# A change to a kernel

A Trainium2 kernel in raw Bass. Each change is traced through the code before it is run; then its result is given, and at the end why.

## The inputs

From the reference program:

~~~python
D_MODEL = 1024
BATCH = 1
SEQ = 256
DEPTH = 2
N_EVEN = (DEPTH + 1) // 2
N_ODD = DEPTH // 2
NORM_EPS = 1e-6
SSD_HEAD_DIM = 64
SSD_HEADS = 16
SSD_GROUPS = 2
SSD_HEADS_PER_GROUP = SSD_HEADS // SSD_GROUPS
SSD_STATE = 128
SSD_CHUNK = 128
CONV_WIDTH = 4
D_SSM = SSD_HEADS * SSD_HEAD_DIM
CONV_DIM = D_SSM + 2 * SSD_GROUPS * SSD_STATE
GLA_HEADS = 4
GLA_KEY_DIM = D_MODEL // 2
GLA_VAL_DIM = D_MODEL
GLA_HEAD_K = GLA_KEY_DIM // GLA_HEADS
GLA_HEAD_V = GLA_VAL_DIM // GLA_HEADS
GLA_GATE_RANK = 16
GLA_GATE_NORM = 16.0
GLA_CHUNK = 64
IN_SIZES = (D_SSM, CONV_DIM, SSD_HEADS, GLA_KEY_DIM, GLA_KEY_DIM, GLA_VAL_DIM, GLA_VAL_DIM, GLA_GATE_RANK)
IN_COLS = sum(IN_SIZES)
MIX_WIDTH = D_SSM + GLA_VAL_DIM
MLA_HEADS = 16
MLA_NOPE = 64
MLA_ROPE = 32
MLA_V = 64
MLA_Q_RANK = 384
MLA_KV_RANK = 256
ROPE_THETA = 10000.0
ATTN_BLOCK = 128
FFN_HIDDEN = -(-(8 * D_MODEL) // (3 * 256)) * 256
N_RET_HEADS = 4
RET_HEAD_DIM = 128
RET_WIDTH = N_RET_HEADS * RET_HEAD_DIM
def setup_inputs(seed=0):
    out = dict(first_inputs(seed))
    for name, value in second_inputs(seed + 1).items():
        if name != "x":
            out[name + "_2"] = value
    return out
def setup_inputs(seed=0):
    import zlib
    import numpy as np
    out = dict(_drawn_inputs(seed))
    spreads = {}
    factors = {'ssd_norm': 3.811,
     'gla_gk_b': 2.731,
     'gla_norm': 6.016,
     'mix_norm_odd': 8.0,
     'q_lora_norm': 8.0,
     'kv_lora_norm': 8.0,
     'q_nope_norm': 8.0,
     'q_rope_norm': 8.0,
     'k_nope_norm': 8.0,
     'k_rope_norm': 8.0,
     'ffn_norm': 2.72,
     'ret_norm_g_2': 31.237,
     'pool_scale_2': 22.693,
     'conv_b_pw1_2': 31.591,
     'conv_b_dw_2': 46.308,
     'conv_ln_g_2': 108.736,
     'conv_ln_b_2': 200.0,
     'conv_b_pw2_2': 200.0,
     'mixer_norm_g_2': 2.877,
     'ffn_norm_g_2': 8.0}
    for name, (base, spread) in spreads.items():
        noise = np.random.default_rng([zlib.crc32(name.encode()), seed]).standard_normal(out[name].shape)
        drawn = base * np.exp(spread * noise) if base else spread * noise
        out[name] = jnp.asarray(drawn.astype(out[name].dtype))
    for name, factor in factors.items():
        out[name] = (out[name] * factor).astype(out[name].dtype)
    return out
~~~

## The kernel

This version passes the check below. Parts that the changes do not touch are left out, as marked.

~~~python
from contextlib import ExitStack
import numpy as np
import concourse.bass as bass
from concourse import mybir
F32 = mybir.dt.float32
F32R = mybir.dt.float32r
I32 = mybir.dt.int32
U32 = mybir.dt.uint32
ALU = mybir.AluOpType
ACT = mybir.ActivationFunctionType
AX = mybir.AxisListType.X
P = 128
# ... lines 13 to 16 left out
SLOTS = 12
# ... lines 18 to 34 left out
def weight_plan():
    plan = [("w_in_s", 0, 8, 0, 32)]
    def stationary(w, c0, n):
        return [(w, 0, 8, c0 + 256 * j, 256) for j in range(n // 256)]
# ... lines 39 to 71 left out
CHUNK = chunk_numbers()
# ... lines 73 to 91 left out
    def sig(self, key, *names, by=1):
        n = self.count.get(key, 0) + by
        self.count[key] = n
        for name in names:
            self.value[name] = (self.sems[key], n)
        self.latest[key.split(".")[0]] = (self.sems[key], n)
        return self.sems[key], by
    def at(self, name):
        return self.value.get(name, (None, 0))
# ... lines 101 to 115 left out
    def take(self, name, bank=None, keep=False):
# ... lines 117 to 121 left out
        gone = self.tenant.get(bank)
# ... lines 123 to 129 left out
        self.arena, self.at = arena, 0
# ... lines 131 to 135 left out
def cut(ap, a, b=None):
    if b is None:
        return ap.rearrange("p (a b) -> p a b", a=a)
    return ap.rearrange("p (a b c) -> p a b c", a=a, b=b)
def bc(ap, shape, axis):
    return ap.unsqueeze(axis).to_broadcast(shape)
def f32(ap):
    return ap.bitcast(F32)
class SsdTiles:
    def __init__(self, arena):
# ... lines 146 to 152 left out
        self.S = room(1536, 2, 3)
# ... lines 154 to 162 left out
        self.acc = cut(arena[:, a:a + 3072], 12)
        self.xdt = cut(arena[:, 0:2048], 2)
        (self.dtr, self.nabs, self.u, self.w1, self.lw, self.dm, self.e0, self.dt, self.a, self.ea, self.acol,
         self.eac, self.dec) = [small[:, 32 * i:32 * i + 32] for i in range(13)]
class FfnTiles:
    def __init__(self, arena):
        self.gr, self.ur = arena[:, 0:512], arena[:, 512:1024]
        self.sg = cut(arena[:, 1024:2048], 2)
        self.hh = cut(arena[:, 2048:3072], 2)
        self.dg, self.rb = arena[:, 3072:3328], arena[:, 3328:3584]
        self.rb2 = bc(self.rb, [P, 2, 256], 1)
class MlaTiles:
    def __init__(self, arena):
# ... lines 176 to 191 left out
        self.cos, self.sin = cut(self.c1[:, 256:288], 2), cut(self.c1[:, 288:320], 2)
# ... lines 193 to 222 left out
class ConfTiles:
    def __init__(self, arena):
        room = Room(arena)
        self.rows = room(1024)
        self.up = room(8 * 286, 8)
        self.cv = room(2048, 8)
        self.dn = room(2048, 2)
        self.sg = room(512, 2)
        self.bst = room(24)
# ... lines 232 to 237 stand in the diff
              ("v", 0, 8, 64, 0), ("v", 8, 8, 64, 0)]
MLA_ROUNDS = [x for h in range(0, 16, 4) for x in ((0, h, 4), (1, h, 2), (1, h + 2, 2))]
HEADS_AT = {0: 3, 3: 4, 4: 5, 6: 6, 7: 7}
KV_SLOTS = (8, 9, 10, 11, 0)
def build(nc, d_x, d_ws, d_cols, d_c0, d_c1, d_c2, d_gkw2, d_poolw, d_rows, d_pos, d_diag, d_out):
    ctx = ExitStack()
    with ctx:
        def sb(name, shape, dt=F32):
# ... lines 246 to 249 left out
        both = sb("both", [P, SLOTS, 512], F32R)
        ahi, alo = both[:, :, 0:256], both[:, :, 256:512]
        xt = sb("xt", [P, 2, 1024])
        cols = sb("cols", [P, NCOL])
        c0 = sb("c0", [P, NC0])
        st = sb("st", [P, 256])
# ... lines 256 to 267 left out
        sig, at, last = tally.sig, tally.at, tally.last
        spots = {}
        ssd, ffn, mla, ret, conf = (T(arena) for T in (SsdTiles, FfnTiles, MlaTiles, RetTiles, ConfTiles))
        final_g = arena[:, 6144:7168]
        final_x = cut(arena[:, 4096:6144], 2)
        ones = c0[:, C0["ones"][0]:C0["ones"][0] + 128]
        ident = c0[:, 0:128]
# ... lines 275 to 277 left out
        mhalf = st[:, 128:129]
        eps = c0[:, C0["eps"][0]:C0["eps"][0] + 1]
        sc = 96.0 ** -0.5
        mx, sums = st[:, 32:64], st[:, 64:96]
        def col(name, i=0, n=1, parts=P):
            a = COLS[name][0] + i
            return cols[0:parts, a:a + n]
        def width(n):
            return PLAN[n][2] * PLAN[n][4]
        def bank(name):
            return banks[spots.get(name, 0)]
        def half(c):
            return slice(512 * c, 512 * c + 512)
# ... lines 291 to 301 left out
        def sp_program(e):
            for t in range(2):
                sp_load(e, f"x{t}", xt[:, t, :], d_x[0, t * P:(t + 1) * P, :])
            sp_load(e, "ident", ident, d_c0[:, 0:128])
# ... lines 306 to 341 left out
        def pe_program(e):
            ring = Ring(spots)
            def claim(name, b=None, keep=False):
                b, gone = ring.take(name, b, keep)
                if gone:
                    e.wait_ge(*at(gone))
                return banks[b]
            def weights(n):
                e.wait_ge(*at(f"lo{n}"))
                h, l = split_parts(n)
                return cut(h, PLAN[n][2]), cut(l, PLAN[n][2])
# ... lines 353 to 359 left out
            def stationary(key, n, b, done, first=None, mid=None):
                wh, wl = weights(n)
                for i in range(2):
                    if mid and i == 1:
                        mid()
                    for k in range(8):
                        if n == 1 and i == 0 and k == 4:
                            e.wait_ge(*at("lo1.b"))
                        if first is not None and i == 0:
                            e.wait_ge(*at(f"xlo{first}.{k}"))
                        m = mm3(b[:, 256 * i:256 * i + 256], wh[:, k, 128 * i:128 * i + 128],
                                wl[:, k, 128 * i:128 * i + 128], ahi[:, k, :], alo[:, k, :], k == 0, k == 7)
                m.then_inc(*sig(key, done, f"done{n}"))
            def paired(key, n, names, spot, done, mid=None):
                wh, wl = weights(n)
                for i in range(2):
# ... lines 376 to 378 left out
                    for k in range(8):
                        fs = slice(128 * i, 128 * i + 128)
                        e.matmul(b[:, :], wh[:, k, fs], both[:, k, :], start=k == 0, stop=k == 7,
                                 skip_group_check=True)
                        m = e.matmul(b[:, 256:512], wl[:, k, fs], ahi[:, k, :], start=False, stop=k == 7,
                                     skip_group_check=True)
                    m.then_inc(*sig(key, f"{done}.{i}", *([f"done{n}"] if i else [])))
            def moving(key, n, bs, ncols, k0, done=None, first=None, mid=None, at_k=2):
                wh, wl = weights(n)
# ... lines 388 to 397 left out
                m.then_inc(*sig(key, f"done{n}", *([done] if done else [])))
            def open_out(s):
                return [claim(f"out{s}.{t}{c}", 4 + 2 * t + c) for t in range(2) for c in range(2)]
            def rows_out(key, s, n, bs, slots, ready, first, final, mid=None):
                wh, wl = weights(n)
# ... lines 403 to 413 left out
                m.then_inc(*sig(key, f"done{n}", f"sum{s}.11"))
# ... lines 415 to 425 left out
            def opened(key, n, names, done, s):
                wh, wl = weights(n)
                for k0 in (0, 4):
                    for i in range(2):
# ... lines 430 to 432 left out
                        for k in range(k0, k0 + 4):
                            fs = slice(128 * i, 128 * i + 128)
                            if i == 0:
                                e.wait_ge(*at(f"xlo{s}.{k}"))
                            e.matmul(b[:, :], wh[:, k, fs], both[:, k, :], start=k == 0, stop=k == 7,
                                     skip_group_check=True)
                            m = e.matmul(b[:, 256:512], wl[:, k, fs], ahi[:, k, :], start=False, stop=k == 7,
                                         skip_group_check=True)
                        if k0:
                            m.then_inc(*sig(key, f"{done}.{i}", *([f"done{n}"] if i else [])))
            def turn_x(key, s, src, ready):
                bs = [claim(f"xT{s}.{i}") for i in range(4)]
                for t in range(2):
                    for c in range(2):
                        e.wait_ge(*at(ready(t, c)))
                        for j in range(4 * c, 4 * c + 4):
                            o = 256 * (j % 2) + 128 * t
                            m = tr(bs[j // 2][:, o:o + 128], src[:, t, 128 * j:128 * j + 128])
                            if t == 1 and j % 2:
                                m.then_inc(*sig(key, f"xT{s}.{j // 2}"))
# ... lines 453 to 462 left out
            def ssd_stage():
                key, T = "pe.ssd", ssd
                e.wait_ge(*at("in.ident"))
                turn_x(key, 0, T.zs, lambda t, c: f"ssd.xn{t}{c}")
                def small():
                    b = claim("small")
                    wh, wl = weights(0)
# ... lines 470 to 533 left out
                def states(h):
# ... lines 535 to 544 left out
                    m.then_inc(*sig(key, f"st{h}"))
# ... lines 546 to 592 left out
                for c in range(2):
                    bs = [claim(f"v{c}.{t}") for t in range(2)]
# ... lines 595 to 603 left out
                for c in range(4):
                    bs = [claim(f"gz{c}.{t}") for t in range(2)]
# ... lines 606 to 634 left out
                bs = open_out(0)
# ... lines 636 to 642 left out
            def ffn_stage(f):
                s, key = 2 * f + 1, f"pe.ffn{f}"
                def rstd_rows():
                    b = claim(f"f{f}.rb", 4)
                    e.wait_ge(*at(f"f{f}.dg"))
                    e.matmul(b[:, 0:256], ones, ffn.dg, start=True, stop=True).then_inc(*sig(key, f"f{f}.rbm"))
                following = (lambda: turn_half(("pe.mla", "pe.ret")[f], s + 1, 0)) if f < 2 else None
                for j in range(12):
# ... lines 651 to 657 left out
                    if j == 1:
                        bs = open_out(s)
# ... lines 660 to 664 left out
            def mla_stage():
# ... lines 666 to 668 left out
                bs = [claim(f"dq0.{t}", 2 + t) for t in range(2)]
                moving(key, n0, bs, 512, 0, None, 2, lambda: turn_half(key, 2, 1))
                moving(key, n0 + 1, bs, 512, 4, "dqm0", 2)
                bs = [claim(f"dq1.{t}") for t in range(2)]
                moving(key, n0 + 2, bs, 160, 0, "dqm1", None,
                       lambda: turn_slots(key, "cqT", lambda t, j: T.cq[:, t, 128 * j:128 * j + 128], 3, "dq0.1.gone"), 4)
                def project(bi):
# ... lines 676 to 678 left out
                    wh, wl = weights(n)
                    cc = 512 if bi in (4, 6) else 0
                    for t in range(2):
# ... lines 682 to 689 left out
                        m.then_inc(*sig(key, f"pjm{bi}.{t}", *([f"done{n}"] if fin else [])))
# ... lines 691 to 752 left out
                bs = open_out(2)
# ... lines 754 to 761 left out
            def ret_stage():
# ... lines 763 to 774 left out
                def scores():
                    for t in range(2):
                        b = claim(f"rs{t}")
                        e.wait_ge(*at("rkh1"))
                        for h in range(4):
                            sl = slice(128 * t, 128 * t + 128)
# ... lines 781 to 804 left out
                for i in range(5):
                    bs = [claim(f"rp{i}.{t}", None if i else 2 + t) for t in range(2)]
                    n = CHUNK["ret_w_in", 2 * i]
                    moving(key, n, bs, 512, 0, None, None if i else 4, None if i else lambda: turn_half(key, 4, 1))
# ... lines 809 to 812 left out
                    moving(key, n + 1, bs, 512, 4, f"rpm{i}", 4 if i == 0 else None)
# ... lines 814 to 835 left out
                bs = open_out(4)
                ring.over = (0, 1, 2, 3)
                for j in range(2):
                    rows_out(key, 4, CHUNK["mix_w_out", j], bs, (4 + 2 * j, 5 + 2 * j),
                             (f"plo{2 * j}", f"plo{2 * j + 1}"), j == 0, False)
                turn_slots(key, "roT", lambda t, j: T.q[:, t, 128 * j:128 * j + 128], 4, "ro1")
                for j in range(2):
                    rows_out(key, 4, CHUNK["mix_w_out", 2 + j], bs, (8 + 2 * j, 9 + 2 * j),
                             (f"rlo{2 * j}", f"rlo{2 * j + 1}"), False, j == 1,
                             (lambda: turn_half("pe.ffn2", 5, 0)) if j else None)
# ... lines 846 to 852 stand in the diff
                    b = claim(name, spot)
                    e.wait_ge(*at(f"up{ft}"))
                    for i in range(ON_PE[ft]):
                        n, w = DIAG0[ft] + i, 31 - ON_PE[ft] + i
                        if i == mid:
                            then()
                        if i == 0 or n % 16 == 0:
                            e.wait_ge(*at(f"in.diag{n // 16}"))
                        m = e.matmul(b[:, 0:tokens.stop - tokens.start], T.diag[:, n, :],
                                     T.up[:, ft, w + tokens.start:w + tokens.stop], start=i == 0, stop=w == 30 and ft < 7)
                    if ft < 7:
                        m.then_inc(*sig(key, f"{name}.m"))
                    else:
                        e.wait_ge(*at("sum7"))
                        m = e.matmul(b[:, 0:128], ident, T.part[:, 1, tokens], start=False, stop=True)
# ... lines 868 to 874 left out
                def turn(t, c, spot):
                    b = claim(f"ct{t}{c}", spot)
                    e.wait_ge(*at(f"dn{t}{c}"))
                    for i in range(4):
                        m = tr(b[:, 128 * i:128 * i + 128], T.dn[:, t, 512 * c + 128 * i:512 * c + 128 * i + 128])
                    m.then_inc(*sig(key, f"ctm{t}{c}"))
                def out_part(t, j, bs, mid=None):
                    wh, wl = weights(CHUNK["pw2", j])
                    for c in range(2):
                        if mid and c:
                            mid()
                        for k in range(2):
                            e.wait_ge(*at(f"clo{2 * j + k}.{t}"))
                            m = mm3(bs[c][:, :], ahi[:, 2 * j + k, 128 * t:128 * t + 128],
# ... lines 889 to 896 stand in the diff
                    ring.take(f"acc{ft}", 5 + ft % 3)
                taps(6, "tp6.0", 3, slice(0, 128))
                stats_of(0, 0, 2)
                stats_of(1, 0, 0)
                taps(7, "tp7.0", 1, slice(0, 128))
                taps(6, "tp6.1", 7, slice(128, 256), 8, lambda: stats_of(0, 1, 5))
                taps(7, "tp7.1", 4, slice(128, 256), 10, lambda: turn(0, 0, 3))
                turn(0, 1, 2)
# ... lines 905 to 923 left out
        def act_program(e):
            def hi(n):
# ... lines 926 to 928 left out
                if n not in EARLY and PLACE[n] >= NH:
                    e.wait_ge(*at(f"done{RING[PLACE[n] - NH]}"))
                e.activation(split_parts(n)[0], raw_part(n), ACT.Copy).then_inc(*sig("act.hi", f"hi{n}"))
            def run(key, name, out, a, func, **kw):
                e.activation(out, a, func, **kw).then_inc(*sig(key, *([name] if name else [])))
            def own():
                e.wait_ge(*last("act"))
            def squares(key, s, t, c, spot):
                e.wait_ge(*at(xname(s, t, c)))
                i = 2 * t + c
                run(key, f"sq{s}.{t}{c}", banks[spot][:, :], xt[:, t, half(c)], ACT.Square, accum_out=st[:, i:i + 1])
                if s:
                    tally.value[f"out{s - 1}.{t}{c}.gone"] = at(f"sq{s}.{t}{c}")
            def fill_x(key, s, gname, g0, part=range(4)):
                for i in part:
                    e.wait_ge(*at(f"xT{s}.{i}"))
                    for j in range(2):
                        k = 2 * i + j
                        run(key, f"xhi{s}.{k}", ahi[:, k, :], bank(f"xT{s}.{i}")[:, 256 * j:256 * j + 256], ACT.Copy,
                            scale=col(gname, g0 + k))
            def opening(key, s, gname, g0, n):
                squares(key, s, 0, 0, 4)
                squares(key, s, 1, 0, 6)
                fill_x(key, s, gname, g0, (0, 1))
                hi(n)
                squares(key, s, 0, 1, 5)
                fill_x(key, s, gname, g0, (2, 3))
                squares(key, s, 1, 1, 7)
            def fill(key, turned, slots, names, gains, free=None):
                e.wait_ge(*at(turned))
                if free is not None:
                    e.wait_ge(*at(f"done{free}"))
                for j, slot in enumerate(slots):
                    kw = {} if gains[j] is None else {"scale": gains[j]}
                    run(key, names[j], ahi[:, slot, :], bank(turned)[:, 256 * j:256 * j + 256], ACT.Copy, **kw)
            def ssd_stage():
                key, T = "act.ssd", ssd
                for t in range(2):
                    for c in range(2):
                        squares(key, 0, t, c, 2 * t + c)
                for t in range(2):
                    e.wait_ge(*at(f"r0.{t}"))
                    run(key, f"ssd.xn{t}0", T.zs[:, t, 0:512], xt[:, t, 0:512], ACT.Copy, scale=st[:, 4 + t:5 + t])
                hi(0)
                e.wait_ge(*at("in.cols"))
                fill_x(key, 0, "mix_norm_even", 0)
# ... lines 975 to 990 left out
                for j in range(6):
# ... lines 992 to 997 left out
                    for i in range(2):
                        ft = 2 * j + i
                        run(key, f"acc{ft}", T.acc[:, ft, :], b[:, 256 * i:256 * i + 256], ACT.Identity,
                            scale=col("conv_w", 36 + ft), bias=col("conv_b", ft))
# ... lines 1002 to 1006 left out
                    if j == 2:
# ... lines 1008 to 1010 left out
                        for h in range(4):
                            run(key, f"X{h}", T.X[:, 256 * h:256 * h + 256],
                                bank(f"gk{h // 2}")[:, 256 * (h % 2):256 * (h % 2) + 256], ACT.Identity,
                                bias=col("gk_b", h))
# ... lines 1015 to 1101 left out
            def late_squares(key, s):
                for c in range(2):
                    squares(key, s, 1, c, 6 + c)
            def ffn_stage(f):
                s, key = 2 * f + 1, f"act.ffn{f}"
                def corrections(name, done, out):
                    for i in range(2):
                        e.wait_ge(*at(f"{done}.{i}"))
                        run(key, f"{name}.{i}.fix", out[:, 256 * i:256 * i + 256], bank(f"{name}.{i}")[:, 256:512], ACT.Copy)
                opening(key, s, "ffn_norm" if f < 2 else "ffn_norm_g", 8 * (f % 2), CHUNK[f"up{f}", 0])
                for j in range(12):
                    if j < 11:
# ... lines 1114 to 1131 left out
                        if j >= 2:
                            e.wait_ge(*at(f"done{CHUNK[f'down{f}', j - 2]}"))
# ... lines 1134 to 1143 left out
            def mla_stage():
# ... lines 1145 to 1151 left out
                for t in range(2):
                    e.wait_ge(*at(f"r2.{t}"))
                    run(key, f"dq0.{t}.gone", T.cq[:, t, 0:512], bank(f"dq0.{t}")[:, :], ACT.Copy,
                        scale=st[:, 4 + t:5 + t])
# ... lines 1156 to 1161 left out
                for t in range(2):
                    run(key, f"dq1.{t}.gone", T.cq[:, t, 512:672], bank(f"dq1.{t}")[:, 0:160], ACT.Copy,
                        scale=st[:, 4 + t:5 + t])
# ... lines 1165 to 1192 left out
                def turn_heads(hp):
                    e.wait_ge(*at(f"qT{hp}"))
                    run(key, f"qh{hp}", T.qT[0:96, 2 * hp:2 * hp + 2, :], cut(bank(f"qt{hp}")[0:96, :], 2), ACT.Copy,
                        scale=col("qfull", 0, 1, 96))
                    tally.value[f"qt{hp}.gone"] = at(f"qh{hp}")
                def attend(i):
# ... lines 1199 to 1202 left out
                    for h in range(nh):
                        c = 16 * t + h0 + h
                        run(key, f"exp{i}", S[:, nk * h:nk * h + nk], S[:, nk * h:nk * h + nk], ACT.Exp,
                            bias=mx[:, c:c + 1], accum_out=sums[:, c:c + 1])
                def turn_p(i):
                    if i % 2 == 0:
# ... lines 1209 to 1211 left out
                        run(key, f"cp{i}", T.PT[0], bank(f"P{i}")[:, :], ACT.Copy)
# ... lines 1213 to 1228 left out
                def turn(j):
                    s0 = 8 + (2 * j) % 4
                    fill(key, f"at{j}.0", [s0, s0 + 1], [f"ahi{j}.0", f"ahi{j}.1"], [None, None],
# ... lines 1232 to 1237 left out
            def root(key, i):
# ... lines 1239 to 1241 left out
                run(key, f"root{i}", mla.stats[:, a:a + nh], mla.stats[:, a:a + nh], ACT.Sqrt, scale=1.0 / d, bias=eps)
            def ret_stage():
                key, T = "act.ret", ret
                opening(key, 4, "mixer_norm_g", 0, CHUNK["ret_w_in", 1])
                for i, dst in enumerate((T.q, T.k, T.v, T.g, T.u)):
# ... lines 1247 to 1252 left out
                    if i == 3:
                        for hp in range(2):
                            e.wait_ge(*at(f"rkT{hp}"))
                            run(key, f"rkh{hp}", T.kT[:, 2 * hp:2 * hp + 2, :], cut(bank(f"rkt{hp}")[:, :], 2), ACT.Copy)
# ... lines 1257 to 1260 left out
                    for t in range(2):
                        if i == 0:
                            e.wait_ge(*at(f"r4.{t}"))
                        run(key, f"rp{i}.{t}.gone", dst[:, t, :], bank(f"rp{i}.{t}")[:, :],
                            ACT.Silu if i == 3 else ACT.Copy, scale=st[:, 4 + t:5 + t])
# ... lines 1266 to 1268 left out
                    if i == 2:
                        for hp in range(2):
                            e.wait_ge(*at(f"rqT{hp}"))
                            run(key, f"rqh{hp}", T.qT[:, 2 * hp:2 * hp + 2, :], cut(bank(f"rqt{hp}")[:, :], 2), ACT.Copy)
                            tally.value[f"rqt{hp}.gone"] = at(f"rqh{hp}")
                    if i == 3:
                        e.wait_ge(*at("rstm"))
                        run(key, "sta", T.sta, bank("rst")[:, :], ACT.Copy)
# ... lines 1277 to 1279 left out
                for i in range(4):
                    e.wait_ge(*at(f"pom{i}"))
                    run(key, f"yT{i}", T.yT[:, i, :], bank(f"po{i}")[:, 0:256], ACT.Copy)
                    tally.value[f"po{i}.gone"] = at(f"yT{i}")
                for i in range(4):
                    e.wait_ge(*at(f"pwm{i}"))
                    run(key, f"phi{i}", ahi[:, 4 + i, :], bank(f"pw{i}")[:, 0:256], ACT.Copy, scale=col("pool_scale", i))
                for j in range(2):
                    hi(CHUNK["mix_w_out", j] + 2)
                for j in range(2):
                    fill(key, f"roT.{j}", [8 + 2 * j, 9 + 2 * j], [f"rhi{2 * j}", f"rhi{2 * j + 1}"],
                         [col("ret_norm", 2 * j), col("ret_norm", 2 * j + 1)])
# ... lines 1292 to 1302 stand in the diff
                        w = 1 + ON_DVE[ft] + i
                        if i == 0:
                            if ft >= 3:
                                e.wait_ge(*at(f"part.gone{ft - 3}"))
                            run(key, f"part{ft}", T.part[:, ft % 3, :], T.up[:, ft, w:w + 256], ACT.Copy,
                                scale=col("w_dw", 8 * w + ft))
                            continue
                        if made[0] >= NX:
                            e.wait_ge(*at(f"summed{made[0] - NX}"))
                        run(key, f"prod{made[0]}", T.prod[:, made[0] % NX, :], T.up[:, ft, w:w + 256], ACT.Copy,
                            scale=col("w_dw", 8 * w + ft))
                        made[0] += 1
                def gate(ft):
# ... lines 1316 to 1323 stand in the diff
                    run(key, f"tap0.{ft}", bank(f"acc{ft}")[:, 0:256], T.up[:, ft, 0:256], ACT.Identity,
                        scale=col("w_dw", ft), bias=col("b_dw", ft))
                for p in range(8):
                    if p:
                        gate(p - 1)
                    hi(CHUNK["pw1", p] + 2)
                    if p:
                        first_tap(p - 1)
                        products(p - 1, 0, 4)
# ... lines 1333 to 1337 left out
                run(key, None, T.sg[:, 0, 0:1], T.sg[:, 0, 0:1], ACT.Silu)
                hi(CHUNK["pw2", 2])
                def turn(t):
                    s = slice(128 * t, 128 * t + 128)
                    for ft in range(8):
                        e.wait_ge(*at(f"ctm{t}{ft // 4}"))
                        run(key, f"cz{ft}.{t}", T.cv[:, ft, s], bank(f"ct{t}{ft // 4}")[:, 128 * (ft % 4):128 * (ft % 4) + 128],
                            ACT.Silu, scale=col("ln_g", ft), bias=col("ln_b", ft))
                        if ft:
                            e.wait_ge(*at(f"cz{ft - 1}.{t}"))
                            run(key, f"chi{ft - 1}.{t}", ahi[:, ft - 1, s], T.cv[:, ft - 1, s], ACT.Copy)
# ... lines 1349 to 1351 left out
                    run(key, f"chi7.{t}", ahi[:, 7, s], T.cv[:, 7, s], ACT.Copy)
# ... lines 1353 to 1364 left out
            late_squares("act.end", 8)
        def dve_program(e):
            def own():
                e.wait_ge(*last("dve"))
            def lo(n, a=0, b=None):
                if n >= len(PLAN):
                    return
                b = b or width(n)
                e.wait_ge(*at(f"hi{n}"))
                h, l = split_parts(n)
                e.tensor_tensor(l[:, a:b], raw_part(n)[:, a:b], f32(h[:, a:b]), ALU.subtract).then_inc(
                    *sig("dve.lo", f"lo{n}"))
            def tt(key, names, out, a, b, op):
                e.tensor_tensor(out, a, b, op).then_inc(*sig(key, *names))
            def ts(key, names, out, a, s1, op0, s2=None, op1=None):
                if op1 is None:
                    e.tensor_scalar(out, a, s1, None, op0).then_inc(*sig(key, *names))
                else:
                    e.tensor_scalar(out, a, s1, s2, op0, op1).then_inc(*sig(key, *names))
            def stt(key, names, out, a, s, b, op0, op1):
                e.scalar_tensor_tensor(out=out, in0=a, scalar=s, in1=b, op0=op0, op1=op1).then_inc(*sig(key, *names))
# ... lines 1386 to 1389 left out
            def sum_squares(key, s, t):
                e.wait_ge(*at(f"sq{s}.{t}1"))
                tt(key, [f"ss{s}.{t}"], st[:, 4 + t:5 + t], st[:, 2 * t:2 * t + 1], st[:, 2 * t + 1:2 * t + 2], ALU.add)
            def fill_x(key, s, gname, g0, part=range(8)):
                for k in part:
                    i, j = k // 2, k % 2
                    e.wait_ge(*at(f"xhi{s}.{2 * i + 1}"))
                    stt(key, [f"xlo{s}.{k}"] + ([f"xT{s}.{i}.gone"] if j else []), alo[:, k, :],
                        bank(f"xT{s}.{i}")[:, 256 * j:256 * j + 256], col(gname, g0 + k), f32(ahi[:, k, :]), ALU.mult,
                        ALU.subtract)
            def fill(key, turned, slots, his, los, gains):
                for j, slot in enumerate(slots):
                    names = [los[j]] + ([turned + ".gone"] if j == len(slots) - 1 else [])
                    src = bank(turned)[:, 256 * j:256 * j + 256]
                    e.wait_ge(*at(his[-1]))
                    if gains[j] is None:
                        tt(key, names, alo[:, slot, :], src, f32(ahi[:, slot, :]), ALU.subtract)
                    else:
                        stt(key, names, alo[:, slot, :], src, gains[j], f32(ahi[:, slot, :]), ALU.mult, ALU.subtract)
            def residual(key, s, t, part=range(2)):
                for c in part:
                    e.wait_ge(*at(f"sum{s}.{t}{c}"))
                    v = xt[:, t, half(c)]
                    tt(key, [f"x{s + 1}.{t}{c}"], v, v, bank(f"out{s}.{t}{c}")[:, :], ALU.add)
# ... lines 1414 to 1425 left out
            def ssd_stage():
# ... lines 1427 to 1435 left out
                e.tensor_tensor(wlo[:, 1, 0:1024], raw[:, 1, 0:1024], f32(whi[:, 1, 0:1024]), ALU.subtract).then_inc(
# ... lines 1437 to 1488 left out
                def states(h):
                    s_ = T.S[:, h % 2]
                    e.wait_ge(*at(f"st{h}"))
# ... lines 1492 to 1558 left out
                for i in range(4):
                    lo(9 + i)
                    if i == 0:
                        own()
                        for h in range(4):
                            hs = slice(256 * h, 256 * h + 256)
                            e.tensor_tensor_scan(T.X[:, hs], reset, T.U[:, hs], 0.0, ALU.mult, ALU.add).then_inc(
# ... lines 1566 to 1629 left out
                def turn(j):
                    slots = [(8 + 2 * j) % 12, (9 + 2 * j) % 12]
                    gains = [col("gla_norm", i) if j < 4 else col("ssd_norm", 2 * (j - 4) + i) for i in range(2)]
# ... lines 1633 to 1644 left out
                for c in range(2):
                    for g in range(2):
                        i = 8 + 2 * c + g
                        ts(key, ["ys"], T.zs[:, c, half(g)], T.zs[:, c, half(g)], st[:, i:i + 1], ALU.mult)
# ... lines 1649 to 1652 left out
            def ffn_stage(f):
                s, key = 2 * f + 1, f"dve.ffn{f}"
                def add_halves(name, out):
                    for i in range(2):
                        v = out[:, 256 * i:256 * i + 256]
                        e.wait_ge(*at(f"{name}.{i}.fix"))
                        tt(key, [f"{name}.{i}.gone"], v, v, bank(f"{name}.{i}")[:, 0:256], ALU.add)
                opening(key, s, "ffn_norm" if f < 2 else "ffn_norm_g", 8 * (f % 2), CHUNK[f"up{f}", 0])
                for j in range(12):
                    if j < 11:
# ... lines 1663 to 1665 left out
                        if j == 0:
                            e.wait_ge(*at(f"r{s}"))
                            for t in range(2):
                                ts(key, [f"f{f}.dg"], ffn.dg[:, 128 * t:128 * t + 128], ident, st[:, 4 + t:5 + t], ALU.mult)
# ... lines 1670 to 1672 left out
                        tt(key, [f"f{f}.g{j}"], cut(ffn.gr, 2), cut(ffn.gr, 2), ffn.rb2, ALU.mult)
                        lo(CHUNK[f"up{f}", j] + 2)
                        add_halves(f"f{f}.u{j}", ffn.ur)
                        own()
                        tt(key, [], cut(ffn.ur, 2), cut(ffn.ur, 2), ffn.rb2, ALU.mult)
# ... lines 1678 to 1681 left out
                        tt(key, [f"f{f}.h{j}"], ffn.hh[:, j % 2, :], ffn.sg[:, j % 2, :], ffn.ur, ALU.mult)
                        if j < 10:
                            lo(CHUNK[f"down{f}", j - 1] + 2 if j else CHUNK[f"gate{f}", 1] + 2)
                        for i in range(2):
                            slot = 8 + (2 * j + i) % 4
                            e.wait_ge(*at(f"f{f}.hhi{j}.{i}"))
                            tt(key, [f"f{f}.hlo{j}.{i}"], alo[:, slot, :], ffn.hh[:, j % 2, 256 * i:256 * i + 256],
                               f32(ahi[:, slot, :]), ALU.subtract)
                        for n in EARLY:
                            if EARLY[n] == CHUNK[f"up{f}", j] + 3:
                                lo(n)
# ... lines 1693 to 1703 stand in the diff
                opening(key, 2, "mix_norm_odd", 0, n0 + 1)
                e.wait_ge(*at("in.c1"))
                for i, (tab, a) in enumerate(((T.cos, 0), (T.sin, 16), (T.cos, 16), (T.sin, 0))):
                    tt(key, ["tabs"], T.tabs[4 + i], tab, bc(col("k_rope_norm", a, 16), [P, 2, 16], 1), ALU.mult)
                tt(key, [], T.cosq[:, :, 0:16], T.cos, bc(col("q_rope_norm", 0, 16), [P, 2, 16], 1), ALU.mult)
                tt(key, [], T.cosq[:, :, 16:32], T.cos, bc(col("q_rope_norm", 16, 16), [P, 2, 16], 1), ALU.mult)
                stt(key, [], T.sinq[:, :, 0:16], T.sin, -1.0, bc(col("q_rope_norm", 16, 16), [P, 2, 16], 1), ALU.mult, ALU.mult)
                tt(key, [], T.sinq[:, :, 16:32], T.sin, bc(col("q_rope_norm", 0, 16), [P, 2, 16], 1), ALU.mult)
                lo(n0 + 2)
                lo(CHUNK["w_ukv", 1])
                fill(key, "cqT.0", [8, 9], ["cqhi0", "cqhi1"], ["cqlo0", "cqlo1"], [col("q_lora", 0), col("q_lora", 1)])
                fill(key, "cqT.1", [10], ["cqhi2"], ["cqlo2"], [col("q_lora", 2)])
                lo(CHUNK["w_o", 0])
                e.wait_ge(*at("mla.rk"))
                for t in range(2):
                    ts(key, [f"kr{t}"], T.kr[:, t, :], T.cq[:, t, 640:672], st[:, 12 + t:13 + t], ALU.mult)
# ... lines 1720 to 1726 left out
                def finish(i):
# ... lines 1728 to 1733 left out
                    stt(key, [f"pj{bi}.{t}.gone"] + names, dst, cut(bank(f"pj{bi}.{t}")[:, :], nh), st[:, a:a + 1],
                        bc(scales(i), [P, nh, d], 2), ALU.mult, ALU.mult)
                for bi in range(5):
                    for t in range(2):
# ... lines 1738 to 1741 left out
                        e.tensor_reduce(scales(i), cut(T.sqb[t], MLA_BLOCKS[bi][2]), AX, ALU.add).then_inc(
# ... lines 1743 to 1745 left out
                    if bi == 0:
                        fill(key, "kvT.0", [11, 0], ["kvhi0", "kvhi1"], ["kvlo0", "kvlo1"],
                             [col("kv_lora", 0), col("kv_lora", 1)])
                def turn_heads(hp):
                    e.wait_ge(*at(f"kT{hp}"))
                    ts(key, [f"kh{hp}", f"kt{hp}.gone"], T.kT[0:96, 2 * hp:2 * hp + 2, :], cut(bank(f"kt{hp}")[0:96, :], 2),
                       col("kfull", 0, 1, 96), ALU.mult, sc, ALU.mult)
                def attend(i):
# ... lines 1754 to 1760 left out
                    tt(key, [f"S{i}.gone"], cut(S, nh), cut(bank(f"S{i}")[:, :], nh),
                       bc(T.maskadd[:, 256 - nk:256], [P, nh, nk], 1), ALU.add)
                    own()
                    e.tensor_reduce(m, cut(S, nh), AX, ALU.max, negate=True).then_inc(*sig(key, f"m{i}"))
# ... lines 1765 to 1770 left out
                def mix(i):
                    t, h0, nh = MLA_ROUNDS[i]
                    g = h0 // 8
                    if (h0 + nh) % 8 == 0:
# ... lines 1775 to 1778 left out
                        tt(key, [f"mix{t}{g}.gone", f"att{g}.{t}"], cut(T.o[:, t, half(g)], 8),
                           cut(bank(f"mix{t}{g}")[:, :], 8), bc(sums[:, c:c + 8], [P, 8, 64], 2), ALU.mult)
# ... lines 1781 to 1805 left out
            def ret_stage():
                key, T = "dve.ret", ret
                opening(key, 4, "mixer_norm_g", 0, CHUNK["ret_w_in", 1])
                p1, p2 = 6.28125, 0.0019340515136718750
# ... lines 1810 to 1828 left out
                def rotate(src, rot, t, name):
# ... lines 1830 to 1837 left out
                    tt(key, [], r4[:, :, 0:64], r4[:, :, 0:64], tmp4, ALU.subtract)
# ... lines 1839 to 1842 left out
                    tt(key, [name], r4[:, :, 64:128], r4[:, :, 64:128], tmp4, ALU.add)
                for i in range(5):
                    n = CHUNK["ret_w_in", 2 * i]
                    lo(n + 2)
                    if i == 0:
# ... lines 1848 to 1851 left out
                        for t in range(2):
                            ts(key, [], T.ang[:, 64 * t:64 * t + 64], T.cst("invf"), T.ps[:, 2 + t:3 + t], ALU.mult)
# ... lines 1854 to 1862 left out
                    if i == 3:
                        own()
                        tt(key, ["kd"], cut(T.kd, 4), cut(T.tk[:, 0, :], 4), bc(T.cst("kdec"), [P, 4, 128], 2), ALU.mult)
# ... lines 1866 to 1892 left out
                tt(key, ["cross.gone"], cut(ro[:, 1, :], 4), cut(bank("cross")[:, :], 4),
# ... lines 1894 to 1896 left out
                tt(key, ["bi1.gone"], ro[:, 1, :], ro[:, 1, :], bank("bi1")[:, :], ALU.add)
                moments(1)
                for i in range(4):
                    e.wait_ge(*at(f"phi{i}"))
                    stt(key, [f"plo{i}", f"pw{i}.gone"], alo[:, 4 + i, :], bank(f"pw{i}")[:, 0:256], col("pool_scale", i),
                        f32(ahi[:, 4 + i, :]), ALU.mult, ALU.subtract)
                e.wait_ge(*at("rp3.1.gone"))
                for t in range(2):
                    e.wait_ge(*at(f"rr{t}"))
                    for h in range(4):
                        i = 4 * t + h
                        a = ro[:, t, 128 * h:128 * h + 128]
                        ts(key, [], a, a, T.mv[:, 2 * i:2 * i + 1], ALU.subtract, T.mv[:, 2 * i + 1:2 * i + 2], ALU.mult)
                    own()
                    tt(key, [f"ro{t}"], ro[:, t, :], ro[:, t, :], T.g[:, t, :], ALU.mult)
                for j in range(2):
                    lo(CHUNK["mix_w_out", j] + 2)
                for j in range(2):
                    fill(key, f"roT.{j}", [8 + 2 * j, 9 + 2 * j], [f"rhi{2 * j}", f"rhi{2 * j + 1}"],
                         [f"rlo{2 * j}", f"rlo{2 * j + 1}"], [col("ret_norm", 2 * j), col("ret_norm", 2 * j + 1)])
# ... lines 1917 to 1929 stand in the diff
                    e.wait_ge(*at(f"tap0.{ft}" if w == 1 else name))
                    stt(key, [name] + ([f"acc{ft}.gone"] if end and b == 256 else []), T.cv[:, ft, a:b] if end else acc,
                        T.up[:, ft, w + a:w + b], col("w_dw", 8 * w + ft), acc, ALU.mult, ALU.add)
                def taps(p, a, b):
                    for i in range(a, b):
                        w = 1 + FIRST[p - 1] + i
                        if p and w <= ON_DVE[p - 1]:
                            tap(p - 1, w)
# ... lines 1938 to 1946 stand in the diff
                    tt(key, [("dx" if ON_POOL[ft] and ft < 7 else "dw") + name[2:], f"{name}.gone"], T.cv[:, ft, a:b], T.cv[:, ft, a:b],
                       bank(name)[:, 0:b - a], ALU.add)
                def stats_of(t, c):
                    e.wait_ge(*at(f"lnT{t}{c}"))
                    e.bn_stats(T.bst[:, 12 * t + 6 * c:12 * t + 6 * c + 6], bank(f"ln{t}{c}")[:, :]).then_inc(*sig(key))
                def aggregate(t):
                    own()
                    e.bn_aggr(T.mv[:, 2 * t:2 * t + 2], T.bst[:, 12 * t:12 * t + 12]).then_inc(*sig(key, f"cmv{t}"))
                def normal(t, c):
                    e.wait_ge(*at(f"cr{t}"))
                    ts(key, [f"ln{t}{c}.gone", f"dn{t}{c}"], T.dn[:, t, half(c)], bank(f"ln{t}{c}")[:, :],
                       T.mv[:, 2 * t:2 * t + 1], ALU.subtract, T.mv[:, 2 * t + 1:2 * t + 2], ALU.mult)
                def losses(t, fts):
                    for ft in fts:
                        s = slice(128 * t, 128 * t + 128)
                        e.wait_ge(*at(f"chi{ft}.{t}"))
                        tt(key, [f"clo{ft}.{t}"], alo[:, ft, s], T.cv[:, ft, s], f32(ahi[:, ft, s]), ALU.subtract)
                for p in range(8):
# ... lines 1965 to 1967 left out
                    lo(CHUNK["pw1", p] + 2)
# ... lines 1969 to 2003 left out
                for t in range(2):
                    tt(key, [], xt[:, t, :], xt[:, t, :], T.rows, ALU.add)
# ... lines 2006 to 2016 left out
            sum_squares("dve.end", 8, 1)
            e.wait_ge(*at("in.fg"))
            for t in range(2):
                e.wait_ge(*at(f"r8.{t}"))
                stt("dve.end", [f"end.{t}"], final_x[:, t, :], xt[:, t, :], st[:, 4 + t:5 + t], final_g, ALU.mult, ALU.mult)
        def pool_program(e):
            e.memset(mhalf, -0.5).then_inc(*sig("pool.ssd"))
            def own():
                e.wait_ge(*last("pool"))
            def tt(key, names, out, a, b, op):
                e.tensor_tensor(out, a, b, op).then_inc(*sig(key, *names))
# ... lines 2028 to 2030 left out
            def rstd(key, name, ap, n):
                e.tensor_scalar(ap, ap, 1.0 / n, EPS, ALU.mult, ALU.add).then_inc(*sig(key))
# ... lines 2033 to 2096 left out
            for t in range(2):
                vv = cut(ret.mv[:, 8 * t:8 * t + 8], 4)[:, :, 1]
                e.wait_ge(*at(f"mv{t}"))
                e.tensor_scalar(vv, vv, EPS, None, ALU.add).then_inc(*sig("pool.ret"))
# ... lines 2101 to 2108 left out
            for ft in range(8):
                acc = conf.part[:, ft % 3, :]
                for i in range(1, ON_POOL[ft]):
# ... lines 2112 to 2115 left out
                    e.wait_ge(*at(f"prod{made}"))
# ... lines 2117 to 2121 left out
            for t in range(2):
# ... lines 2123 to 2126 left out
                e.tensor_scalar(vv, vv, EPS, None, ALU.add).then_inc(*sig("pool.conf"))
# ... lines 2128 to 2214 left out
    for name, key in (("qfull", "q_nope_norm"), ("kfull", "k_nope_norm")):
# ... lines 2216 to 2225 left out
    for ft in range(8):
# ... lines 2227 to 2250 left out
~~~

## The check

Each version is built for the chip and then run in the instruction-level simulator with its race detector on. The run must end, and the outputs must be finite and agree with the reference within bounds. A version can fail by a data race, a semaphore race, a deadlock, NaN or inf, wrong values, a read of memory that it has not written, or a refusal by the build. The simulator fills memory that was never written with NaN and refuses most reads of bytes that still belong to an earlier tile. The race detector takes semaphore waits and drains, with what follows from them, as order. Queue order serves between TensorE's matmuls and transposes, except in the row-tile case below; on another engine it does not order a compute instruction's write after an earlier compute instruction's read, whatever the distance. It also counts as data races, when nothing orders them, two engines on one PSUM bank and 32-partition quadrant, reads included; two matmuls from different row tiles of one tiling mode into one bank and quadrant; and two Pool instructions in which different Q7 cores both read or both write the same 16 partitions, the cores being counted from each operand's start partition. A wait on an engine's compute instruction covers its earlier compute instructions. Most reads of SBUF or PSUM bytes last written under another tensor's name are refused, padding included.

## Change 1, to the kernel above

~~~diff
--- before.py
+++ after.py
@@ -232,6 +232,7 @@
         self.mv = room(4)
         self.part = room(256 * 3, 3)
         self.prod = room(256 * NX, NX)
+        self.dg = cut(self.prod[:, 0, :], 2)
         self.diag = room(2048 * len(DIAG_LOADS), 16 * len(DIAG_LOADS))
 SSD_UNITS = [(c, g, hh) for c in range(2) for g in range(2) for hh in range(2)]
 MLA_BLOCKS = [("q", 0, 16, 32, 64), ("q", 0, 8, 64, 0), ("q", 8, 8, 64, 0), ("k", 0, 8, 64, 0), ("k", 8, 8, 64, 0),
@@ -846,7 +847,6 @@
             def conf_stage():
                 key, T = "pe.conf", conf
                 ring.over, ring.turn = tuple(range(8)), 0
-                turn_x(key, 6, T.dn, lambda t, c: f"conf.xn{t}{c}")
                 for ft in range(8):
                     spots[f"acc{ft}"] = 5 + ft % 3
                 def taps(ft, name, spot, tokens, mid=None, then=None):
@@ -889,8 +889,36 @@
                                     alo[:, 2 * j + k, 128 * t:128 * t + 128], wh[:, k, half(c)], wl[:, k, half(c)],
                                     j == 0 and k == 0, False)
                     m.then_inc(*sig(key, *([f"done{CHUNK['pw2', j]}"] if t else [])))
+                def turned(t):
+                    for c in range(2):
+                        b = claim(f"xT6.{t}{c}", 2 * t + c)
+                        e.wait_ge(*at(f"dg6.{t}"))
+                        for j in range(4):
+                            m = e.matmul(b[:, 128 * j:128 * j + 128], xt[:, t, 512 * c + 128 * j:512 * c + 128 * j + 128],
+                                         T.dg[:, t, :], start=True, stop=True)
+                        m.then_inc(*sig(key, f"xT6.{t}{c}"))
+                def first_chunk(n):
+                    wh, wl = weights(n)
+                    bs = [claim(f"p1.0.{i}", 4 + i) for i in range(2)]
+                    for t in range(2):
+                        s = slice(128 * t, 128 * t + 128)
+                        for k in range(8):
+                            if t == 0 and k == 4:
+                                turned(1)
+                            e.wait_ge(*at(f"xlo6.{k}.{t}"))
+                            for i in range(2):
+                                fs = slice(128 * i, 128 * i + 128)
+                                e.matmul(cut(bs[i], 2)[:, :, s], wh[:, k, fs], cut(both[:, k, :], 2)[:, :, s], start=k == 0,
+                                         stop=k == 7, skip_group_check=True)
+                                m = e.matmul(bs[i][:, 256 + 128 * t:384 + 128 * t], wl[:, k, fs], ahi[:, k, s], start=False,
+                                             stop=k == 7, skip_group_check=True)
+                    m.then_inc(*sig(key, "p1m0", f"done{n}"))
+                turned(0)
                 for p in range(8):
-                    stationary(key, CHUNK["pw1", p], claim(f"p1.{p}", p % 3), f"p1m{p}", 6 if p == 0 else None)
+                    if p:
+                        stationary(key, CHUNK["pw1", p], claim(f"p1.{p}", p % 3), f"p1m{p}")
+                    else:
+                        first_chunk(CHUNK["pw1", 0])
                     if 1 <= p <= 6:
                         taps(p - 1, f"tp{p - 1}", 3 + (p - 1) % 2, slice(0, 256))
                 for ft in (5, 6, 7):
@@ -1292,11 +1320,17 @@
                 hi(CHUNK["mix_w_out", 2] + 2)
             def conf_stage():
                 key, T = "act.conf", conf
-                late_squares(key, 6)
-                for t in range(2):
-                    e.wait_ge(*at(f"r6.{t}"))
-                    run(key, f"conf.xn{t}0", T.dn[:, t, 0:512], xt[:, t, 0:512], ACT.Copy, scale=st[:, 4 + t:5 + t])
-                fill_x(key, 6, "mixer_norm_g", 8)
+                def rounded(t, a, b):
+                    for k in range(a, b):
+                        e.wait_ge(*at(f"xT6.{t}{k // 4}"))
+                        run(key, f"xhi6.{k}.{t}", ahi[:, k, 128 * t:128 * t + 128],
+                            bank(f"xT6.{t}{k // 4}")[:, 128 * (k % 4):128 * (k % 4) + 128], ACT.Copy,
+                            scale=col("mixer_norm_g", 8 + k))
+                squares(key, 6, 1, 0, 6)
+                rounded(0, 0, 2)
+                squares(key, 6, 1, 1, 7)
+                rounded(0, 2, 8)
+                rounded(1, 0, 8)
                 made = [0]
                 def products(ft, a, b):
                     for i in range(a, min(b, ON_POOL[ft])):
@@ -1316,8 +1350,12 @@
                     e.wait_ge(*at(f"p1m{ft}"))
                     if ft >= 2:
                         e.wait_ge(*at(f"up{ft - 2}"))
-                    run(key, f"sg{ft}", T.sg[:, ft % 2, :], bank(f"p1.{ft}")[:, 256:512], ACT.Sigmoid,
-                        bias=col("b_pw1", 8 + ft))
+                    if ft == 0:
+                        for i in range(2):
+                            run(key, f"p1.0.fix{i}", T.prod[:, 10 + i, :], bank(f"p1.0.{i}")[:, 256:512], ACT.Copy)
+                        e.wait_ge(*at("p1.0.1.gone"))
+                    run(key, f"sg{ft}", T.sg[:, ft % 2, :], bank(f"p1.{ft}")[:, 256:512] if ft else T.prod[:, 11, :],
+                        ACT.Sigmoid, bias=col("b_pw1", 8 + ft))
                 def first_tap(ft):
                     e.wait_ge(*at(f"up{ft}"))
                     e.wait_ge(*at(f"acc{ft - 3}.gone" if ft >= 3 else "sq6.11"))
@@ -1693,11 +1731,15 @@
                     if j == 10:
                         lo(CHUNK[f"down{f}", 9] + 2)
                 if f > 1:
-                    lo(CHUNK[f"down{f}", 10] + 2)
-                    residual(key, s, 0)
-                    if f == 3:
-                        sum_squares(key, 8, 0)
-                    residual(key, s, 1)
+                    n = CHUNK[f"down{f}", 10] + 2
+                    residual(key, s, 0, (0,))
+                    lo(n, 0, 512)
+                    residual(key, s, 0, (1,))
+                    lo(n, 512, 1024)
+                    sum_squares(key, s + 1, 0)
+                    residual(key, s, 1, (0,))
+                if f == 3:
+                    residual(key, s, 1, (1,))
             def mla_stage():
                 key, T = "dve.mla", mla
                 n0 = CHUNK["w_dqkv", 0]
@@ -1917,13 +1959,26 @@
                 lo(CHUNK["mix_w_out", 2] + 2)
             def conf_stage():
                 key, T = "dve.conf", conf
+                def root_matrix(t):
+                    e.wait_ge(*at(f"r6.{t}"))
+                    ts(key, [f"dg6.{t}"], T.dg[:, t, :], ident, st[:, 4 + t:5 + t], ALU.mult)
+                def losses_x(t, a, b):
+                    for k in range(a, b):
+                        s = slice(128 * t, 128 * t + 128)
+                        e.wait_ge(*at(f"xhi6.{k}.{t}"))
+                        stt(key, [f"xlo6.{k}.{t}"] + ([f"xT6.{t}{k // 4}.gone"] if k % 4 == 3 else []), alo[:, k, s],
+                            bank(f"xT6.{t}{k // 4}")[:, 128 * (k % 4):128 * (k % 4) + 128], col("mixer_norm_g", 8 + k),
+                            f32(ahi[:, k, s]), ALU.mult, ALU.subtract)
+                root_matrix(0)
+                residual("dve.ffn2", 5, 1, (1,))
+                losses_x(0, 0, 4)
+                sum_squares(key, 6, 1)
+                losses_x(0, 4, 6)
+                root_matrix(1)
+                losses_x(0, 6, 8)
+                losses_x(1, 0, 8)
+                lo(CHUNK["pw1", 1], 1024, 2048)
                 e.memset(T.up[:, :, 0:30], 0.0).then_inc(*sig(key))
-                for t in range(2):
-                    sum_squares(key, 6, t)
-                for t in range(2):
-                    e.wait_ge(*at(f"r6.{t}"))
-                    ts(key, [f"conf.xn{t}1"], T.dn[:, t, 512:1024], xt[:, t, 512:1024], st[:, 4 + t:5 + t], ALU.mult)
-                fill_x(key, 6, "mixer_norm_g", 8)
                 def tap(ft, w, a=0, b=256):
                     name, end = f"dwt{ft}" + (f".{a // 128}" if ft == 7 else ""), w == ON_DVE[ft]
                     acc = bank(f"acc{ft}")[:, a:b]
@@ -1938,9 +1993,16 @@
                         if i < min(FIRST[p], ON_DVE[p]):
                             tap(p, 1 + i, 0, 128 if p == 7 else 256)
                 def gated(ft):
+                    if ft == 0:
+                        for i in (1, 0):
+                            e.wait_ge(*at(f"p1.0.fix{i}"))
+                            tt(key, [f"p1.0.{i}.gone"], T.prod[:, 10 + i, :], T.prod[:, 10 + i, :],
+                               bank(f"p1.0.{i}")[:, 0:256], ALU.add)
+                        own()
                     e.wait_ge(*at(f"sg{ft}"))
-                    stt(key, [f"up{ft}", f"p1.{ft}.gone"], T.up[:, ft, 30:286], bank(f"p1.{ft}")[:, 0:256], col("b_pw1", ft),
-                        T.sg[:, ft % 2, :], ALU.add, ALU.mult)
+                    stt(key, [f"up{ft}", f"p1.{ft}.gone"], T.up[:, ft, 30:286],
+                        bank(f"p1.{ft}")[:, 0:256] if ft else T.prod[:, 10, :], col("b_pw1", ft), T.sg[:, ft % 2, :],
+                        ALU.add, ALU.mult)
                 def add_taps(ft, name, a=0, b=256):
                     e.wait_ge(*at(f"{name}.m"))
                     e.wait_ge(*at(f"dwt{ft}" + (f".{a // 128}" if ft == 7 else "")))
~~~

### Trace

**Step 1. The hunks.**
- H1: `T.dg` becomes a [128, 2, 128] view of `prod[:, 0, :]`.
- H2: TensorE loses `turn_x(key, 6, ...)`, its four bank claims and its waits on `conf.xn*`.
- H3: new `turned(t)` (banks 2t+c, product with `T.dg`, signals `xT6.{t}{c}`) and `first_chunk` (banks 4, 5, named `p1.0.{i}`, waits `xlo6.{k}.{t}`, signals `p1m0`).
- H4: ScalarE fills `ahi` per token half through `rounded`; the squares use banks 6, 7.
- H5: `gate(0)` copies columns 256:512 of both banks to `prod[:, 10]`, `prod[:, 11]`; the sigmoid reads `prod[:, 11]`.
- H6: the VectorE feed-forward tail splits `lo(n)` into 0:512 and 512:1024; `residual(5, 1, (1,))` moves for f = 2.
- H7: VectorE `conf_stage` gains `root_matrix`, `losses_x` and `lo(CHUNK["pw1", 1], 1024, 2048)`.
- H8: `gated(0)` adds columns 0:256 of the banks into `prod[:, 10 + i]`.

**Step 2. `turned` and `T.dg`.** `root_matrix(t)` waits `r6.{t}` and writes `ident` times `st[:, 4+t]`, a diagonal of the row scales. The matmul has `xt[:, t, 128 columns]` stationary and `T.dg[:, t, :]` moving, so out[feature, token] = x[token, feature] · scale[token]. That equals the removed scale followed by a transpose. Operands are fp32 in SBUF, the output is 128 fp32 columns in one bank. Four `start=True` matmuls share a bank, but none accumulates afterwards, and only bits are cleared, so the data stays.

Is `xt` final when read? `dg6.0` follows `r6.0`; `sum_squares(key, 6, 0)` waits `sq6.01`, and `squares` waits on `xname(s, t, c)`. For t = 1, `sum_squares(key, 6, 1)` waits `sq6.11`, which follows the moved residual. The Pool lines that link `ss6.t` to `r6.t` are left out.

Is `T.dg` overwritten early? `prod[:, 0]` is next written in `products(0, ...)`, after `gate(0)` waits `p1m0`; that signal sits on a matmul issued after `turned(1)`, and matmuls complete in order. Closed by `e.wait_ge(*at(f"p1m{ft}"))`.

**Step 3. Two engines on banks 0 to 3.** The passing `fill_x` on VectorE waits `xhi{s}.{2*i+1}`, ScalarE's last read of that bank, before its first read. The new `losses_x` waits only `xhi6.{k}.{t}`. For t = 0, bank 0 holds k = 0..3. VectorE k = 0 waits `xhi6.0.0`, then reads `bank("xT6.00")[:, 0:128]`. ScalarE's next instruction, k = 1 of `rounded(0, 0, 2)`, waits only `xT6.00` and reads `[:, 128:256]` of the same bank on all 128 partitions.

Does anything else order them? Before `losses_x(0, 0, 4)` VectorE waits `r6.0` and `sum5.11`; both precede `xhi6.0.0` in the flow and say nothing of k = 1. ScalarE k = 1, 2, 3 wait on nothing from `losses_x`; `squares(key, 6, 1, 1, 7)` waits on the residual, which lies before `losses_x` in VectorE's queue. The Trainium skill, "PSUM — Partial Sum Buffer", states that ScalarE and VectorE reads of one bank and quadrant collide even at disjoint columns, and the check counts the pair as a race. The same pattern holds at k = 4..6 (bank 1), and for t = 1 at banks 2 and 3. Only k = 3 and k = 7 wait for the bank's last ScalarE read. This pair is unordered on every schedule.

**Step 4. Accumulation bits in `first_chunk`.** t = 0, k = 0: `start=True` clears bank `bs[i]`, writes columns 0:128 and 256:384; the second matmul adds onto 256:384. k = 1..7 accumulate. `turned(1)` at k = 4 writes banks 2, 3, not 4, 5. t = 1, k = 0: `start=True` clears the bits of the whole bank again, but t = 0's sums are complete and never added to; columns 128:256 and 384:512 are written fresh, and `bs[i][:, 384:512]` is the target of the second matmul. The sums are right.

**Step 5. Cycles.** `turned(1)` waits `dg6.1`. `root_matrix(1)` follows `losses_x(0, 4, 6)`, which needs `xhi6.5.0`, which needs `xT6.01` from `turned(0)`, already issued. `sum_squares(key, 6, 1)` needs `sq6.11`, issued after `rounded(0, 0, 2)` and needing the moved residual, which precedes `losses_x(0, 0, 4)`; k = 2 of that call then gets `xhi6.2.0`. `rounded(1, 0, 8)` needs `xT6.1c` from `turned(1)`, reached at t = 0, k = 4 after `xlo6.3.0`. No cycle among these. `weights(n)` in `first_chunk` needs the `lo` of `pw1` chunk 0, signalled in the feed-forward tail.

**Step 6. Claims of banks 4 and 5.** `claim("p1.0.i", 4+i)` waits on the tenant's `.gone`, `out5.0i.gone`, set to `sq6.0i` by `squares`. The ScalarE lines that issue those squares are left out; `sum_squares(key, 6, 0)` depends on them. `taps(1, "tp1", 4, ...)` claims bank 4 after `p1.0.0.gone`. `acc0` is bank 5: `first_tap(0)` waits `up0`, which follows the `own()` after both adds in `gated(0)`, so VectorE's read of bank 5 is complete. Chunk p = 1 claims bank 1 after `xT6.01.gone` (k = 7), p = 3 bank 0 after `xT6.00.gone`.

**Step 7. `gate(0)` and `gated(0)`.** ScalarE reads bank 4 (`fix0`), then bank 5 (`fix1`). VectorE waits `fix1` first, which covers `fix0`, before either bank read. The sigmoid waits `p1.0.1.gone`; the `stt` reads `prod[:, 10]` after `own()`. Later writes of `prod[:, 10]` by `products` come after `first_tap` waits on `up0`. Indices 10 and 11 need `NX` of at least 12; `NX` is left out.

**Step 8. The split `lo`.** `pw1` chunks have `PLAN[n][2]` = 8 and 256 columns as `stationary` indexes them, so the width is 2048. For f = 2, n = `CHUNK["down2", 10] + 2` gets columns 0:1024 only. The new H7 line finishes 1024:2048 of `CHUNK["pw1", 1]`, which fits if n is that chunk; the lines that fix the numbering are left out. The name `lo{n}` takes its last value, so `weights` waits for the final part. For f = 3, `lo` returns when n exceeds the plan. `sum_squares(key, 8, 0)` keeps its wait on `sq8.01`.

**Step 9. Removed waits.** `late_squares(key, 6)` is replaced by the same two calls. `turn_x`'s waits guarded `T.dn`, now unused here. The writes to `ahi` and `alo` slots 0..7 follow `xT6.*`, a TensorE signal that covers earlier matmul reads. The memset of `T.up[:, :, 0:30]` now stands later, ahead of `up0` in VectorE's queue, and a wait on `up0` covers it.

**Step 10. Weighing.** Values, accumulation bits and the wait graph hold on the printed lines. The fault of step 3 is certain: `losses_x` reads bank 0 after `xhi6.0.0` alone while `rounded` still reads that bank for k = 1..3. It is met at the opening of `conf_stage`. The forecast is a data race, a PSUM bank conflict between ScalarE and VectorE.

Verdict before the run: it fails with a data race (chance of passing: 4 in 100).

### Result

The version failed with a data race.

~~~text
PsumBankConflict: PSUM bank conflict (core 0): DVE READ(pb0) and the earlier Activation READ(pb0) both use PSUM bank 0, partitions 0-31, and nothing orders them: the earlier instruction is Activation instruction #690 and engine DVE is only synchronized with Activation instructions through #686.
Prior Instruction I-12456 : ACT Activation wait:S[s_pe_conf]>=1 out=[dt.float32r@both_set+1536:[[6144, 128], [1, 128]]] in=[dt.float32@pb0_set+384:[[512, 128], [1, 128]], 0, dt.float32@cols_set+124:[[553, 128], [1, 1]], 0] func=ActivationFunctionType.Copy  update:S[s_act_conf]++1
Current Instruction I-10175 : DVE TensorScalarPtr wait:S[s_act_conf]>=2 out=[dt.float32r@both_set+256:[[6144, 128], [1, 128]]] in=[dt.float32@pb0_set:[[512, 128], [1, 128]], dt.float32@cols_set+121:[[553, 128], [1, 1]], dt.float32@both_set:[[6144, 128], [1, 128]]] op0=AluOpType.mult reverse0=False op1=AluOpType.subtract reverse1=False apply_transpose=False is_tensor_scalar_addr=False is_scalar_tensor_tensor=True is_tensor_tensor_scan=False negate_second_output=False  update:S[s_dve_conf]++1
~~~

## Trying a fix

Step 3 of the trace found this. Activation #690 is `rounded`'s k = 3 (`pb0_set+384`); the DVE wait `s_act_conf>=2` is `xhi6.0.0`, #686. A repair must make `losses_x` wait for the last ScalarE read of each bank, in all four banks.

~~~diff
--- before.py
+++ after.py
@@ -1966,5 +1966,5 @@
                     for k in range(a, b):
                         s = slice(128 * t, 128 * t + 128)
-                        e.wait_ge(*at(f"xhi6.{k}.{t}"))
+                        e.wait_ge(*at(f"xhi6.{k // 4 * 4 + 3}.{t}"))
                         stt(key, [f"xlo6.{k}.{t}"] + ([f"xT6.{t}{k // 4}.gone"] if k % 4 == 3 else []), alo[:, k, s],
                             bank(f"xT6.{t}{k // 4}")[:, 128 * (k % 4):128 * (k % 4) + 128], col("mixer_norm_g", 8 + k),
~~~

VectorE now reads each of banks 0 to 3 only after `xhi6.3.t` or `xhi6.7.t`, ScalarE's last read there. The new risk is a cycle: `xhi6.3.0` needs `sq6.11`, whose residual precedes `losses_x(0, 0, 4)`, and `xhi6.7.0` needs only `turned(0)`, so none appears. `turned(1)` still gets `dg6.1`. Building the version shows that `prod[:, 11]` exists. The left-out squares and chunk numbering could still hide a second fault. Chance of passing: 87 in 100.

The patched version passed the check.

The pass confirms that waiting on each bank's last ScalarE read removes the conflict in the simulator; the patched version was not run on a chip. It cures the fault and adds no needless order. It gives up VectorE's reads beside ScalarE's within a bank. The forecast's "`xhi6.7.0` needs only `turned(0)`" is false: `rounded(0, 2, 8)` also follows `squares(key, 6, 1, 1, 7)`, and so needs the moved residual. The "must" of the try is too strict as well: waits that hand the bank back and forth, so that every ScalarE read and every VectorE read of it are ordered one way or the other, would also remove the race.

## Why change 1 failed

The deciding rule is the one in the Trainium skill, "PSUM — Partial Sum Buffer": two engines on one bank and quadrant collide, reads and disjoint columns included. Before the change, `fill_x` on VectorE waited on `xhi{s}.{2 * i + 1}`, the last ScalarE read of the bank. A chip would be harmed whenever the reads overlap: that page reports status 1004 and wrong read data.

The trace in hindsight. Step 3 decided it. It worked the pair against ScalarE's k = 1; the message names k = 3, which steps 3 and 10 also list as unordered.

Step 2 (the Pool link to `r6.t`), step 6 (the squares `sq6.00`, `sq6.01`), step 7 (`NX` of at least 12) and step 8 (the chunk numbering behind the split `lo`) rested on left-out lines. The patched version leaves `gate`, `gated`, `first_chunk` and the `lo` calls unchanged and passes, so those doubts close for the simulator check. The trace named no second fault, and the run showed none.

To carry over. When a change has ScalarE and VectorE both read slices of one PSUM bank and quadrant, list the slices per bank and check that the second engine's first read waits on the first engine's last read of that bank, not only on the matching slice, or that waits hand the bank back and forth so that every ScalarE read and every VectorE read of it are ordered one way or the other.
